# Rotary part of the first block's attention scores: full-height contraction against zero-padded rotary keys held in two reused buffers

A Trainium2 kernel in raw Bass, reviewed for correctness before it was run.

## The reference

~~~python
import math
import jax, jax.numpy as jnp
from jax import lax
import numpy as np
D_MODEL = 2048
BATCH = 1
SEQ = 256
DEPTH = 1
H_A = 8
DQK_A = 128
DV_A = 256
D_A = H_A * DV_A
QK_A = H_A * DQK_A
CHUNK = 64
CONV_K = 4
H_B = 16
D_NOPE = 128
D_ROPE = 64
D_HQK = D_NOPE + D_ROPE
D_VB = 128
D_B = H_B * D_VB
Q_LORA = 512
KV_LORA = 512
Q_BLOCK = 128
ROPE_THETA = 10000.0
EPS = 1e-6
NEG_INF = -1e30
SPLIT_SIZES = (QK_A, QK_A, D_A, D_A, H_A, H_A, D_A, Q_LORA, KV_LORA, D_ROPE, D_B, D_MODEL, D_MODEL)
N_IN = sum(SPLIT_SIZES)
def rms_norm(x, g):
    x32 = x.astype(jnp.float32)
    y = x32 * lax.rsqrt(jnp.mean(x32 * x32, axis=-1, keepdims=True) + EPS)
    return (y * g.astype(jnp.float32)).astype(x.dtype)
def causal_depthwise_conv(x, w):
    s_len = x.shape[1]
    xp = jnp.pad(x, ((0, 0), (CONV_K - 1, 0), (0, 0)))
    out = xp[:, CONV_K - 1:] * w[CONV_K - 1]
    for j in range(CONV_K - 1):
        out = out + xp[:, j:j + s_len] * w[j]
    return out
def rope_tables(positions):
    inv_freq = jnp.exp(-math.log(ROPE_THETA) * jnp.arange(0, D_ROPE, 2, dtype=jnp.float32) / D_ROPE)
    ang = positions.astype(jnp.float32)[..., None] * inv_freq
    return jnp.cos(ang)[:, :, None, :], jnp.sin(ang)[:, :, None, :]
def apply_rope(x, cos, sin):
    x32 = x.astype(jnp.float32)
    x1, x2 = jnp.split(x32, 2, axis=-1)
    return jnp.concatenate([x1 * cos - x2 * sin, x2 * cos + x1 * sin], axis=-1).astype(x.dtype)
def mlstm_chunkwise(q, k, v, i_pre, f_pre):
    b_sz, s_len, n_h, dk = q.shape
    dv = v.shape[-1]
    n_chunks = s_len // CHUNK
    f32 = jnp.float32
    def chunks(t):
        t = t.astype(f32).reshape((b_sz, n_chunks, CHUNK, n_h) + t.shape[3:])
        return jnp.moveaxis(t, (1, 3), (0, 2))
    qc_all = chunks(q) * (dk ** -0.5)
    kc_all = chunks(k)
    vc_all = chunks(v)
    ic_all = chunks(i_pre)
    lf_all = jax.nn.log_sigmoid(chunks(f_pre))
    causal = jnp.tril(jnp.ones((CHUNK, CHUNK), dtype=bool))
    def step(carry, xs):
        c_st, n_st, m_st = carry
        qc, kc, vc, ic, fc = xs
        b = jnp.cumsum(fc, axis=-1)
        g = b[..., -1]
        d = jnp.where(causal, b[..., :, None] - b[..., None, :] + ic[..., None, :], NEG_INF)
        inter = b + m_st[..., None]
        m_i = jnp.maximum(jnp.max(d, axis=-1), inter)
        s = jnp.einsum('bhid,bhjd->bhij', qc, kc) * jnp.exp(d - m_i[..., None])
        decay = jnp.exp(inter - m_i)
        num = jnp.einsum('bhij,bhje->bhie', s, vc) + decay[..., None] * jnp.einsum('bhid,bhde->bhie', qc, c_st)
        den = jnp.sum(s, axis=-1) + decay * jnp.einsum('bhid,bhd->bhi', qc, n_st)
        h = num / jnp.maximum(jnp.abs(den), jnp.exp(-m_i))[..., None]
        w = g[..., None] - b + ic
        m_new = jnp.maximum(g + m_st, jnp.max(w, axis=-1))
        carry_scale = jnp.exp(g + m_st - m_new)
        kw = kc * jnp.exp(w - m_new[..., None])[..., None]
        c_new = carry_scale[..., None, None] * c_st + jnp.einsum('bhjd,bhje->bhde', kw, vc)
        n_new = carry_scale[..., None] * n_st + jnp.sum(kw, axis=-2)
        return (c_new, n_new, m_new), h
    init = (jnp.zeros((b_sz, n_h, dk, dv), f32), jnp.zeros((b_sz, n_h, dk), f32), jnp.zeros((b_sz, n_h), f32))
    _, h_all = lax.scan(step, init, (qc_all, kc_all, vc_all, ic_all, lf_all))
    h_all = jnp.moveaxis(h_all, (0, 2), (1, 3)).reshape(b_sz, s_len, n_h, dv)
    return h_all.astype(v.dtype)
def causal_attention(q, k, v):
    b_sz, s_len, n_h, dq = q.shape
    n_blocks = s_len // Q_BLOCK
    scale = dq ** -0.5
    key_idx = jnp.arange(s_len)
    q_blocks = jnp.moveaxis(q.reshape(b_sz, n_blocks, Q_BLOCK, n_h, dq), 1, 0)
    def one_block(args):
        q_blk, blk_id = args
        q_idx = blk_id * Q_BLOCK + jnp.arange(Q_BLOCK)
        s = jnp.einsum('bqhd,bkhd->bhqk', q_blk, k).astype(jnp.float32) * scale
        s = jnp.where(key_idx[None, :] <= q_idx[:, None], s, NEG_INF)
        p = jax.nn.softmax(s, axis=-1).astype(v.dtype)
        return jnp.einsum('bhqk,bkhd->bqhd', p, v)
    o = lax.map(one_block, (q_blocks, jnp.arange(n_blocks)))
    return jnp.moveaxis(o, 0, 1).reshape(b_sz, s_len, n_h, v.shape[-1])
def hybrid_layer(x, cos, sin, norm_g, w_in, gate_bias, conv_w, mlstm_norm_g, w_a,
                 q_lat_g, kv_lat_g, w_uq, w_ukv, q_norm_g, k_norm_g, w_b, w_out):
    b_sz, s_len, _ = x.shape
    h = rms_norm(x, norm_g)
    proj = jnp.einsum('bsd,dn->bsn', h, w_in)
    offsets = [int(o) for o in np.cumsum(SPLIT_SIZES)[:-1]]
    (q_a, k_a, v_a, o_a, i_a, f_a, z_a, c_q, c_kv, k_r, z_b, g_a, g_b) = jnp.split(proj, offsets, axis=-1)
    qk_a = jax.nn.silu(causal_depthwise_conv(jnp.concatenate([q_a, k_a], axis=-1), conv_w))
    q_a, k_a = jnp.split(qk_a, 2, axis=-1)
    h_a = mlstm_chunkwise(q_a.reshape(b_sz, s_len, H_A, DQK_A),
                          k_a.reshape(b_sz, s_len, H_A, DQK_A),
                          v_a.reshape(b_sz, s_len, H_A, DV_A),
                          i_a + gate_bias[:H_A], f_a + gate_bias[H_A:])
    h_a = rms_norm(h_a, mlstm_norm_g.reshape(H_A, DV_A)).reshape(b_sz, s_len, D_A)
    y_a = jnp.einsum('bsc,cd->bsd', jax.nn.sigmoid(o_a) * h_a * jax.nn.silu(z_a), w_a)
    q_b = jnp.einsum('bsr,rn->bsn', rms_norm(c_q, q_lat_g), w_uq).reshape(b_sz, s_len, H_B, D_HQK)
    kv_b = jnp.einsum('bsr,rn->bsn', rms_norm(c_kv, kv_lat_g), w_ukv).reshape(b_sz, s_len, H_B, D_NOPE + D_VB)
    k_nope, v_b = jnp.split(kv_b, [D_NOPE], axis=-1)
    k_b = jnp.concatenate([k_nope, jnp.broadcast_to(k_r[:, :, None, :], (b_sz, s_len, H_B, D_ROPE))], axis=-1)
    q_b = rms_norm(q_b, q_norm_g)
    k_b = rms_norm(k_b, k_norm_g)
    q_b = jnp.concatenate([q_b[..., :D_NOPE], apply_rope(q_b[..., D_NOPE:], cos, sin)], axis=-1)
    k_b = jnp.concatenate([k_b[..., :D_NOPE], apply_rope(k_b[..., D_NOPE:], cos, sin)], axis=-1)
    o_b = causal_attention(q_b, k_b, v_b).reshape(b_sz, s_len, D_B)
    y_b = jnp.einsum('bsc,cd->bsd', o_b * jax.nn.silu(z_b), w_b)
    y = jax.nn.sigmoid(g_a) * y_a + jax.nn.sigmoid(g_b) * y_b
    return x + jnp.einsum('bsd,de->bse', y, w_out)
def first_inputs(seed: int = 0) -> dict:
    key = jax.random.key(seed)
    ks = jax.random.split(key, 16)
    f32 = jnp.float32
    def nrm(k, shape, scale):
        return jax.random.normal(k, shape, f32) * scale
    x = nrm(ks[0], (BATCH, SEQ, D_MODEL), 1.0)
    positions = (jax.random.randint(ks[1], (BATCH, 1), 0, 1024, dtype=jnp.int32)
                 + jnp.arange(SEQ, dtype=jnp.int32)[None, :])
    norm_g = 1.0 + nrm(ks[2], (DEPTH, D_MODEL), 0.02)
    w_in = nrm(ks[3], (DEPTH, D_MODEL, N_IN), D_MODEL ** -0.5)
    kb1, kb2 = jax.random.split(ks[4])
    gate_bias = jnp.concatenate([nrm(kb1, (DEPTH, H_A), 0.1),
                                 jnp.linspace(3.0, 6.0, H_A, dtype=f32)[None, :] + nrm(kb2, (DEPTH, H_A), 0.1)], axis=-1)
    conv_w = nrm(ks[5], (DEPTH, CONV_K, 2 * QK_A), CONV_K ** -0.5)
    mlstm_norm_g = 1.0 + nrm(ks[6], (DEPTH, D_A), 0.02)
    w_a = nrm(ks[7], (DEPTH, D_A, D_MODEL), D_A ** -0.5)
    q_lat_g = 1.0 + nrm(ks[8], (DEPTH, Q_LORA), 0.02)
    kv_lat_g = 1.0 + nrm(ks[9], (DEPTH, KV_LORA), 0.02)
    w_uq = nrm(ks[10], (DEPTH, Q_LORA, H_B * D_HQK), Q_LORA ** -0.5)
    w_ukv = nrm(ks[11], (DEPTH, KV_LORA, H_B * (D_NOPE + D_VB)), KV_LORA ** -0.5)
    q_norm_g = 1.0 + nrm(ks[12], (DEPTH, D_HQK), 0.02)
    k_norm_g = 1.0 + nrm(ks[13], (DEPTH, D_HQK), 0.02)
    w_b = nrm(ks[14], (DEPTH, D_B, D_MODEL), D_B ** -0.5)
    w_out = nrm(ks[15], (DEPTH, D_MODEL, D_MODEL), D_MODEL ** -0.5)
    return {"x": x, "positions": positions, "norm_g": norm_g, "w_in": w_in, "gate_bias": gate_bias,
            "conv_w": conv_w, "mlstm_norm_g": mlstm_norm_g, "w_a": w_a, "q_lat_g": q_lat_g,
            "kv_lat_g": kv_lat_g, "w_uq": w_uq, "w_ukv": w_ukv, "q_norm_g": q_norm_g,
            "k_norm_g": k_norm_g, "w_b": w_b, "w_out": w_out}
def first_block(x, positions, norm_g, w_in, gate_bias, conv_w, mlstm_norm_g, w_a, q_lat_g,
              kv_lat_g, w_uq, w_ukv, q_norm_g, k_norm_g, w_b, w_out):
    cos, sin = rope_tables(positions)
    for l in range(DEPTH):
        x = hybrid_layer(x, cos, sin, norm_g[l], w_in[l], gate_bias[l], conv_w[l], mlstm_norm_g[l],
                         w_a[l], q_lat_g[l], kv_lat_g[l], w_uq[l], w_ukv[l], q_norm_g[l],
                         k_norm_g[l], w_b[l], w_out[l])
    return x
MIX_WIDTH = D_MODEL
FOURIER_WIDTH = MIX_WIDTH // 2
N_FOURIER_GROUPS = 4
FOURIER_GROUP_DIM = FOURIER_WIDTH // N_FOURIER_GROUPS
ATTN_WIDTH = MIX_WIDTH - FOURIER_WIDTH
HEAD_DIM = 128
N_HEADS = ATTN_WIDTH // HEAD_DIM
WINDOW_DILATIONS = ((128, 1), (512, 4), (2048, 16))
D_FF = 4 * D_MODEL
IN_WIDTH = FOURIER_WIDTH + 3 * ATTN_WIDTH
RMS_EPS = 1e-6
def _rmsnorm(x, g):
    xf = x.astype(jnp.float32)
    inv = lax.rsqrt(jnp.mean(xf * xf, axis=-1, keepdims=True) + RMS_EPS)
    return (xf * inv * g.astype(jnp.float32)).astype(x.dtype)
def _alibi_slopes(n_heads):
    return jnp.asarray(2.0 ** (-8.0 * (np.arange(n_heads) + 1) / n_heads), dtype=jnp.float32)
def _dilated_branch(q, k, v, slopes, dilation, radius):
    B, H, S, Dh = q.shape
    M = S // dilation
    blk = radius
    nb = -(-M // blk)
    Mp = nb * blk
    def to_classes(t):
        return t.reshape(B, H, M, dilation, Dh).transpose(0, 1, 3, 2, 4)
    pad0 = ((0, 0), (0, 0), (0, 0))
    qc = jnp.pad(to_classes(q), pad0 + ((0, Mp - M), (0, 0))).reshape(B, H, dilation, nb, blk, Dh)
    kc = jnp.pad(to_classes(k), pad0 + ((blk, Mp - M + blk), (0, 0))).reshape(B, H, dilation, nb + 2, blk, Dh)
    vc = jnp.pad(to_classes(v), pad0 + ((blk, Mp - M + blk), (0, 0))).reshape(B, H, dilation, nb + 2, blk, Dh)
    kw = jnp.concatenate([kc[:, :, :, :-2], kc[:, :, :, 1:-1], kc[:, :, :, 2:]], axis=4)
    vw = jnp.concatenate([vc[:, :, :, :-2], vc[:, :, :, 1:-1], vc[:, :, :, 2:]], axis=4)
    mq = jnp.arange(nb)[:, None, None] * blk + jnp.arange(blk)[None, :, None]
    mk = jnp.arange(nb)[:, None, None] * blk - blk + jnp.arange(3 * blk)[None, None, :]
    rel = mk - mq
    valid = (jnp.abs(rel) <= radius) & (mk >= 0) & (mk < M)
    dist = (dilation * jnp.abs(rel)).astype(jnp.float32)
    s = jnp.einsum('bhrnqd,bhrnkd->bhrnqk', qc, kw).astype(jnp.float32)
    s = s - slopes[None, :, None, None, None, None] * dist
    s = jnp.where(valid, s, -jnp.inf)
    mx = jnp.max(s, axis=-1, keepdims=True)
    p = jnp.exp(s - mx)
    den = jnp.sum(p, axis=-1)
    o = jnp.einsum('bhrnqk,bhrnkd->bhrnqd', p.astype(v.dtype), vw).astype(jnp.float32) / den[..., None]
    def from_classes(t):
        tail = t.shape[5:]
        t = t.reshape((B, H, dilation, Mp) + tail)[:, :, :, :M]
        t = jnp.moveaxis(t, 2, 3)
        return t.reshape((B, H, S) + tail)
    return from_classes(o), from_classes(mx[..., 0]), from_classes(den)
def _dilated_attention(q, k, v):
    slopes = _alibi_slopes(q.shape[1])
    outs, maxes, dens = [], [], []
    for window, dil in WINDOW_DILATIONS:
        o, m, d = _dilated_branch(q, k, v, slopes, dil, (window // 2) // dil)
        outs.append(o); maxes.append(m); dens.append(d)
    mx = jnp.stack(maxes)
    w = jnp.stack(dens) * jnp.exp(mx - jnp.max(mx, axis=0, keepdims=True))
    o = jnp.sum(w[..., None] * jnp.stack(outs), axis=0) / jnp.sum(w, axis=0)[..., None]
    return o
def _fourier_mix(u, w_f):
    B, S, _ = u.shape
    ug = u.reshape(B, S, N_FOURIER_GROUPS, FOURIER_GROUP_DIM).astype(jnp.float32)
    re = jnp.fft.fft2(ug, axes=(1, 3), norm="ortho").real.astype(u.dtype)
    y = jnp.einsum('bsgc,gce->bsge', re, w_f)
    return y.reshape(B, S, FOURIER_WIDTH)
def second_inputs(seed: int = 0) -> dict:
    key = jax.random.key(seed)
    ks = jax.random.split(key, 10)
    f32 = jnp.float32
    x = jax.random.normal(ks[0], (BATCH, SEQ, D_MODEL), f32)
    norm_mix_g = 1.0 + 0.02 * jax.random.normal(ks[1], (DEPTH, D_MODEL), f32)
    w_in = jax.random.normal(ks[2], (DEPTH, D_MODEL, IN_WIDTH), f32) * D_MODEL ** -0.5
    w_fourier = jax.random.normal(ks[3], (DEPTH, N_FOURIER_GROUPS, FOURIER_GROUP_DIM, FOURIER_GROUP_DIM), f32) * FOURIER_GROUP_DIM ** -0.5
    w_out = jax.random.normal(ks[4], (DEPTH, MIX_WIDTH, D_MODEL), f32) * MIX_WIDTH ** -0.5
    norm_mlp_g = 1.0 + 0.02 * jax.random.normal(ks[5], (DEPTH, D_MODEL), f32)
    w_up = jax.random.normal(ks[6], (DEPTH, D_MODEL, D_FF), f32) * D_MODEL ** -0.5
    w_down = jax.random.normal(ks[7], (DEPTH, D_FF, D_MODEL), f32) * D_FF ** -0.5
    norm_final_g = 1.0 + 0.02 * jax.random.normal(ks[8], (D_MODEL,), f32)
    return {"x": x, "norm_mix_g": norm_mix_g, "w_in": w_in, "w_fourier": w_fourier,
            "w_out": w_out, "norm_mlp_g": norm_mlp_g, "w_up": w_up, "w_down": w_down,
            "norm_final_g": norm_final_g}
def second_block(x, norm_mix_g, w_in, w_fourier, w_out, norm_mlp_g, w_up, w_down, norm_final_g):
    B, S, _ = x.shape
    h = x
    for layer in range(DEPTH):
        u = _rmsnorm(h, norm_mix_g[layer])
        proj = jnp.einsum('bsd,de->bse', u, w_in[layer])
        u_f = proj[..., :FOURIER_WIDTH]
        qkv = proj[..., FOURIER_WIDTH:].reshape(B, S, 3, N_HEADS, HEAD_DIM)
        q = jnp.transpose(qkv[:, :, 0], (0, 2, 1, 3)) * (HEAD_DIM ** -0.5)
        k = jnp.transpose(qkv[:, :, 1], (0, 2, 1, 3))
        v = jnp.transpose(qkv[:, :, 2], (0, 2, 1, 3))
        y_f = _fourier_mix(u_f, w_fourier[layer])
        y_a = _dilated_attention(q, k, v).astype(h.dtype)
        y_a = jnp.transpose(y_a, (0, 2, 1, 3)).reshape(B, S, ATTN_WIDTH)
        y = jnp.concatenate([y_f, y_a], axis=-1)
        h = h + jnp.einsum('bse,ed->bsd', y, w_out[layer])
        u = _rmsnorm(h, norm_mlp_g[layer])
        a = jnp.einsum('bsd,df->bsf', u, w_up[layer])
        a = jnp.square(jax.nn.relu(a))
        h = h + jnp.einsum('bsf,fd->bsd', a, w_down[layer])
    return _rmsnorm(h, norm_final_g)
def setup_inputs(seed=0):
    out = dict(first_inputs(seed))
    for name, value in second_inputs(seed + 1).items():
        if name != "x":
            out[name + "_2"] = value
    return out
def reference(
    x, positions, norm_g, w_in, gate_bias, conv_w, mlstm_norm_g, w_a, q_lat_g, kv_lat_g, w_uq,
    w_ukv, q_norm_g, k_norm_g, w_b, w_out, norm_mix_g_2, w_in_2, w_fourier_2, w_out_2,
    norm_mlp_g_2, w_up_2, w_down_2, norm_final_g_2,
):
    x = first_block(
        x, positions, norm_g, w_in, gate_bias, conv_w, mlstm_norm_g, w_a, q_lat_g, kv_lat_g,
        w_uq, w_ukv, q_norm_g, k_norm_g, w_b, w_out,
    )
    return second_block(
        x, norm_mix_g_2, w_in_2, w_fourier_2, w_out_2, norm_mlp_g_2, w_up_2, w_down_2,
        norm_final_g_2,
    )
_drawn_inputs = setup_inputs
def setup_inputs(seed=0):
    import zlib
    import numpy as np
    out = dict(_drawn_inputs(seed))
    spreads = {}
    factors = {'norm_g': 6.729,
     'mlstm_norm_g': 31.607,
     'q_lat_g': 8.0,
     'kv_lat_g': 8.0,
     'q_norm_g': 8.0,
     'k_norm_g': 8.0,
     'norm_mix_g_2': 19.491,
     'norm_mlp_g_2': 19.856,
     'norm_final_g_2': 7.493}
    for name, (base, spread) in spreads.items():
        noise = np.random.default_rng([zlib.crc32(name.encode()), seed]).standard_normal(out[name].shape)
        drawn = base * np.exp(spread * noise) if base else spread * noise
        out[name] = __import__('jax').numpy.asarray(drawn.astype(out[name].dtype))
    for name, factor in factors.items():
        out[name] = (out[name] * factor).astype(out[name].dtype)
    return out
~~~

## The kernel before

This version passed the check below.

Parts that the change does not touch are left out, as marked.

~~~python
import concourse.bass as bass
from concourse import mybir
from contextlib import ExitStack, contextmanager
import numpy as np
P = 128
TOK, TT = 256, 2
D = 2048
KT = D // P
CW = 512
H_A, DK_A, DV_A = 8, 128, 256
H_B, D_NOPE, D_ROPE, D_HQK = 16, 128, 64, 192
H_2, HD_2 = 8, 128
LORA = 512
FG, FD = 4, 256
N_COS = FD // 2 + 1
N_SLABS = 4
EPS = 1e-6
BIG = 1e30
PIECE = 2 * CW
RING = 4
NORM_FULL = 8
NORM_LORA = 2
NORM_UP = 4
UP_W = 256
UP_CHUNKS = D // UP_W
UNITS = 1 + 4 * (4 + 4 + 8 + 4 + 2 + 8) + 14 + 4 * (4 + 4 + 4) + 4 * 8 + 4 * 4 + 4 * N_SLABS * 8
STEPS = 8
SUM_AT = (1, 2, 3)
PAIRS = 2 * N_SLABS - 1
END_ORDER = (2, 3, 0, 1)
UNITS_MLP = UNITS - N_SLABS * 32
UNITS_IN = 1 + 4 * 6
PAIRS_IN = 7
GROUPS_IN = (1, 4)
SUM_AT_IN = [(2, 5)] + [(3, 5)] * 4 + [(2, 5)] * 2
ORDER_IN = [(0, 2, 1, 3, 5, 4, 6, 7) if at[0] == 2 else (0, 2, 3, 1, 5, 4, 6, 7) for at in SUM_AT_IN]
# ... lines 37 to 40 left out
SUM_UNITS = _sum_units()
SUMS_IN = 2 * PAIRS_IN
# ... lines 43 to 51 left out
WHERE, FIRST_PIECE = _pieces()
PIECES = len(WHERE)
DEEP = FIRST_PIECE[UNITS_MLP]
RING_DEEP = RING + 2
# ... lines 56 to 62 left out
CONSTS = {}
PARAMS = {}
# ... lines 65 to 70 left out
N_CONSTS = _columns(CONSTS, [("ident", 128), ("attn_mask", 384), ("ml_mask", 256)])
EARLY = {}
N_EARLY = _columns(EARLY, [("tri", 128), ("ones", 128), ("inv_freq", 32)])
N_PARAMS = _columns(PARAMS, [("norm_g", 16), ("ml_g", 16), ("q_lat_g", 4), ("kv_lat_g", 4), ("q_nope_g", 1),
                             ("k_nope_g", 1), ("mix_g", 16), ("mlp_g", 16), ("conv_w", 64), ("gate_b", 16),
                             ("q_rope_g", 64), ("k_rope_g", 64)])
LATENT = ("r0", "v0", "r1", "v1", "k0", "v2", "k1", "v3", "k2", "q0", "k3", "q1", "q2", "q3")
# ... lines 78 to 87 left out
LATENT_GROUPS = _latent_groups()
ASIDE = (2, 3, 4)
# ... lines 90 to 110 left out
def build(nc, stream, x_in, consts_in, early_in, params_in, pos_in, dft_in, alibi_in, fg_in, wf_in, z_store, ga_store, gb_store,
          out):
    f32, f32r, i32 = mybir.dt.float32, mybir.dt.float32r, mybir.dt.int32
    ALU, ACT, AX = mybir.AluOpType, mybir.ActivationFunctionType, mybir.AxisListType
    MUL, ADD, SUB, MAX, MIN = ALU.mult, ALU.add, ALU.subtract, ALU.max, ALU.min
    ctx = ExitStack()
    with ctx:
        base = 16512
        K = 1024
# ... lines 120 to 217 left out
        sin = little("sin", [P, TT, 32])
        m_fin = little("m_fin", [P, TOK])
        a_nat = little("a_nat", [P, TT, 8])
        expm = little("expm", [P, TT, 8])
# ... lines 222 to 226 left out
        ss_l = little("ss_l", [P, 2, TT])
        ms_l = little("ms_l", [P, 2, TT])
        inv_l = little("inv_l", [P, 2, TT])
        ml_ss = little("ml_ss", [P, TT])
        ml_r = little("ml_r", [P, TT])
        ml_t = little("ml_t", [P, TT])
        ml_ms = little("ml_ms", [P, TT])
        ml_f = little("ml_f", [P, TT])
        ss_kr = little("ss_kr", [P, TT])
        ss_q = little("ss_q", [P, TT, H_B])
        ss_qr = little("ss_qr", [P, TT, H_B])
        inv_q = little("inv_q", [P, TT, H_B])
        ss_k = little("ss_k", [P, TT, 4])
        inv_k = little("inv_k", [P, TT, 4])
        nmax = little("nmax", [P, 2, TT])
        nb = little("nb", [P, 2, TT])
        den = little("den", [P, 2, TT])
        rden = little("rden", [P, TT])
        ss2 = little("ss2", [P, TT, 4])
        inv2 = little("inv2", [P, TT])
        inv3 = little("inv3", [P, TT])
        inv3_sq = little("inv3_sq", [P, TT])
        inv3_neg = little("inv3_neg", [P, TT])
        inv4 = little("inv4", [P, TT])
        assert base + at * K <= nc.sbuf_usable_end, (at, nc.sbuf_usable_end)
        def psum(name, shape=(P, 512)):
            return ctx.enter_context(nc.psum_tensor(name, list(shape), f32))
        proj_all = psum("proj", (P, 4, 512))
        proj = [proj_all[:, i, :] for i in range(4)]
        tbank = [psum(f"tbank{i}") for i in range(2)]
        bank_a = psum("bank_a")
        bank_b = psum("bank_b")
        parts = (tbank + [bank_a, bank_b], proj)
        parts_in = ([bank_a, bank_b] + tbank, proj)
        x_banks = tbank + [proj[2], proj[3], bank_a, bank_b] + tbank
        ident = cst[:, CONSTS["ident"]]
        def w_sums(i):
            if i < 2 * 5:
                return w_sum_vo[:, i % 2, :]
            return (w_sum_z if i < SUMS_IN else w_sum)[:, i % 2, :]
        def par_c(name, i=0):
            s = PARAMS[name]
            return par[:, s.start + i:s.start + i + 1]
        def sem(name):
            return ctx.enter_context(nc.semaphore(name))
        raw_landed = [sem(f"raw_landed{i}") for i in range(RING)]
        w_rounded = sem("w_rounded")
        w_rest = sem("w_rest")
        w_used = sem("w_used")
        proj_read = sem("proj_read")
        t_done = sem("t_done")
        t_hi = sem("t_hi")
        t_by_act = sem("t_by_act")
        t_by_dve = sem("t_by_dve")
        x_ready = [sem(f"x_ready{i}") for i in range(4)]
# ... lines 282 to 300 left out
        a_ready = sem("a_ready")
        a_row = sem("a_row")
        m_row = sem("m_row")
        m_col = sem("m_col")
        m_sum = sem("m_sum")
        m_exp = sem("m_exp")
        conv_done = sem("conv_done")
        conv_sig = sem("conv_sig")
        qk_ready = sem("qk_ready")
        sig = sem("sig")
        gated = sem("gated")
        z_out = sem("z_out")
        z_full = sem("z_full")
        v_ready = sem("v_ready")
        ml_s = sem("ml_s")
        ml_e = sem("ml_e")
        ml_w = sem("ml_w")
        ml_p = sem("ml_p")
        ml_o = sem("ml_o")
        ml_q = sem("ml_q")
        ml_done = sem("ml_done")
        squared = sem("squared")
        roped = sem("roped")
        k_scaled = sem("k_scaled")
        yb_in = [sem(f"yb_in{i}") for i in range(4)]
        s_done = sem("s_done")
        s_read = sem("s_read")
        b_ready = sem("b_ready")
        p_ready = sem("p_ready")
        o_done = sem("o_done")
        o_read = sem("o_read")
        g_in = [sem("ga_in"), sem("gb_in")]
        x_again = sem("x_again")
        res_ready = sem("res_ready")
        alibi_in_s = sem("alibi_in_s")
        dft_in_s = sem("dft_in_s")
        uf_ready = sem("uf_ready")
        f_g = sem("f_g")
        f_ge = sem("f_ge")
        f_r = sem("f_r")
        f_re = sem("f_re")
        f_y = sem("f_y")
        f_hi = sem("f_hi")
        f_lo = sem("f_lo")
        crossed = sem("crossed")
        up_squared = sem("up_squared")
        m_rounded = sem("m_rounded")
        m_rest = sem("m_rest")
        fg_in_s = sem("fg_in_s")
# ... lines 350 to 362 left out
        GATED_IN = 2 + 8 + 8
# ... lines 364 to 370 left out
        def _(sp):
            ident_cols = CONSTS["ident"]
            sp.dma_start(cst[:, ident_cols], consts_in[:, ident_cols]).then_inc(ident_ready, 16)
            for c in range(4):
                if c == 2:
# ... lines 376 to 380 left out
            for u in range(2, RING):
                sp.dma_start(raw[:, u, :], stream[u]).then_inc(raw_landed[u], 16)
            sp.dma_start(cst[:, ident_cols.stop:], consts_in[:, ident_cols.stop:]).then_inc(cst_ready, 16)
            for u in range(RING, UNITS):
                sp.wait_ge(w_rest, FIRST_PIECE[u - RING] + 2)
# ... lines 386 to 388 left out
            for n, c in ((3, 3), (4, 0)):
                cols = slice(c * CW, (c + 1) * CW)
                sp.wait_ge(out_ready, n)
                sp.dma_start(out_v[:, 1, cols], nat[:, 1, cols]).then_inc(stored, 16)
            sp.wait_ge(stored, 16 * 4)
        @block.gpsimd
        def _(pool):
            pool.dma_start(par[:, :], params_in).then_inc(par_ready, 16)
            pool.dma_start(pos_i[:, :], pos_in).then_inc(pos_ready, 16)
            nc.gpsimd.memset(neg_half[:, :], -0.5).then_inc(pool_init, 1)
            nc.gpsimd.memset(v_a[:, :, :, DV_A:DV_A + 1], 1.0).then_inc(pool_init, 1)
            nc.gpsimd.memset(mrow[:, :, 0:P], 0.0).then_inc(pool_init, 1)
            nc.gpsimd.memset(m_fin[:, :], 0.0).then_inc(pool_init, 1)
            pool.wait_ge(pool_init, 1)
            asked = Tally()
            def power(dst, src, width):
                asked.add()
                pool.wait_ge(pow_asked, asked.at())
                nc.gpsimd.tensor_tensor(dst, src, neg_half[:, 0:width], ALU.pow).then_inc(pow_done, 1)
            flat = lambda ap: ap.rearrange("p a b -> p (a b)")
            power(inv1[:, :], ms1[:, :], TT)
            pool.wait_ge(z_full, 1)
            pool.dma_start(z_store, z1[:, :, :]).then_inc(z_out, 16)
            power(flat(inv_l[:, :, :]), flat(ms_l[:, :, :]), 2 * TT)
            for h in range(4):
                power(ml_f[:, :], ml_ms[:, :], TT)
            pool.wait_ge(z_full, 2)
            pool.dma_start(ga_store, z2[:, :, :]).then_inc(z_out, 16)
            for h in range(4, H_A):
                power(ml_f[:, :], ml_ms[:, :], TT)
                pool.wait_ge(z_full, 3 + h - 4)
                c = slice((h - 4) * CW, (h - 3) * CW)
                pool.dma_start(gb_store[:, :, c], z1[:, :, c]).then_inc(z_out, 16)
            for name in LATENT:
                h = slice(4 * int(name[1]), 4 * int(name[1]) + 4)
                if name[0] == "k":
                    power(flat(inv_k[:, :, :]), flat(ss_k[:, :, :]), TT * 4)
                if name[0] == "q":
                    asked.add()
                    pool.wait_ge(pow_asked, asked.at())
                    nc.gpsimd.tensor_tensor(inv_q[:, :, h], ss_q[:, :, h],
                                            neg_half[:, 0:TT * 4].rearrange("p (t h) -> p t h", t=TT),
                                            ALU.pow).then_inc(pow_done, 1)
            pool.wait_ge(w_used, RING + FIRST_PIECE[1 + 4 * 30 + 14])
            for c in range(4):
                cols = slice(c * CW, (c + 1) * CW)
                pool.dma_start(yb[:, :, cols], z_store[:, :, cols]).then_inc(yb_in[c], 16)
            pool.wait_ge(s_done, H_B)
            pool.dma_start(ga[:, :, :], ga_store).then_inc(g_in[0], 16)
            pool.dma_start(gb[:, :, :], gb_store).then_inc(g_in[1], 16)
            pool.wait_ge(w_used, RING + FIRST_PIECE[1 + 4 * 30 + 14 + 4 * 8] + 1)
            pool.dma_start(yb[:, :, :], x_v).then_inc(x_again, 16)
            pool.wait_ge(gated, GATED_IN + 8)
            pool.dma_start(alibi[:, :, :], alibi_in).then_inc(alibi_in_s, 16)
            pool.dma_start(dft[:, :, :], dft_in).then_inc(dft_in_s, 16)
            pool.dma_start(wf[:, :, :, :], wf_in).then_inc(dft_in_s, 16)
            power(inv2[:, :], ms1[:, :], TT)
            power(inv3[:, :], ms1[:, :], TT)
            pool.wait_ge(w_rest, FIRST_PIECE[SUM_UNITS[-1]] + 4)
            pool.dma_start(fg[:, :], fg_in).then_inc(fg_in_s, 16)
            for t in range(TT):
                power(inv4[:, t:t + 1], ms1[:, t:t + 1], 1)
        @block.tensor
        def _(pe):
            piece, chunk, tr = Tally(), Tally(), Tally()
            by_act, by_dve = Tally(), Tally()
            used = {by_act: t_by_act, by_dve: t_by_dve}
            readers = []
            aside = Tally()
            def group(src, by, n=4):
                if len(readers) > 1:
# ... lines 460 to 547 left out
            def gates_slot(j):
# ... lines 549 to 554 left out
                if j == 2:
# ... lines 556 to 558 left out
                    nc.tensor.matmul(bank_a[:, 8:16], ones, lf[:, 0, :], start=True, stop=False)
                    nc.tensor.matmul(bank_a[:, 8:16], tri, lf[:, 1, :], start=False, stop=True).then_inc(f_sum, 1)
                if j == 3:
                    pe.wait_ge(a_ready, 1)
# ... lines 563 to 577 left out
            for i in range(1, 4):
                project(a_hi, a_lo, slot=lambda j: stg_slot(j, i, at=(1, 3)))
            def product(bank, hi, lo, wh, wl, first=False, end=False):
                nc.tensor.matmul(bank[:, :], hi, wh, start=first, stop=False)
                nc.tensor.matmul(bank[:, :], hi, wl, start=False, stop=False)
                return nc.tensor.matmul(bank[:, :], lo, wh, start=False, stop=end)
            def weights(ahead, half):
                s = place_of(piece.n + ahead)
                cols = slice(half * CW, (half + 1) * CW)
                return hi_places[s][:, cols], lo_places[s][:, cols]
            def plain_step(kt, whole, hi, lo, first=False):
                for h in range(2):
                    pe.wait_ge(w_rest, piece.at(1))
# ... lines 591 to 656 left out
            def mlstm_slot(h):
                def slot(j):
                    if h == 0:
                        stg_slot(j, 6)
                    if j == 1:
                        if h == 0:
                            pe.wait_ge(qk_ready, 8)
                            pe.wait_ge(m_row, 1)
                        wait(pe, ml_done, h)
                        q, k = qk_t[:, h, :], qk_t[:, H_A + h, :]
                        nc.tensor.matmul(bank_a[:, 0:TOK], k[:, 0:P], q, start=True, stop=True)
                        nc.tensor.matmul(bank_a[:, TOK:TOK + P], k[:, P:TOK], q[:, P:TOK], start=True, stop=True)
                        nc.tensor.matmul(bank_b[:, 0:TOK], cst[:, h:h + 1].to_broadcast([P, P]), m_fin[:, :],
                                         start=True, stop=True).then_inc(ml_s, 1)
                    if j == 4:
# ... lines 672 to 676 left out
                        nc.tensor.matmul(bank_b[:, 0:DV_A + 1], pt[:, 0:P], v_a[:, 0, h, :], start=True, stop=True)
                        nc.tensor.matmul(bank_a[:, 0:DV_A + 1], pt[:, P:2 * P], v_a[:, 0, h, :], start=True, stop=False)
                        nc.tensor.matmul(bank_a[:, 0:DV_A + 1], pt[:, 2 * P:3 * P], v_a[:, 1, h, :], start=False,
                                         stop=True).then_inc(ml_o, 1)
                return slot
            for h in range(H_A):
                project(a_hi, a_lo, slot=mlstm_slot(h))
            a_first = []
            def latent_slot(c, j):
                for kind, m, part in LATENT_GROUPS[c, j]:
                    if kind == "r":
                        if part == 0:
                            pe.wait_ge(roped, m + 1)
                        group(from_nat(roped_of[m], part), by_act)
                    elif kind == "q":
                        if part == 0:
                            pe.wait_ge(proj_read, 2 * chunk.n)
                        group(from_nat(x_of[f"q{m}"], part), by_act)
                    elif kind == "k":
                        if part == 0:
                            pe.wait_ge(k_scaled, m + 1)
                        group(from_nat(x_of[f"k{m}"], part) if part < 2 else from_nat(shared_of[m], 0), by_act)
                    else:
                        if part == 0:
                            a_first.append(by_dve.n)
                        (group_aside if part in ASIDE else lambda src: group(src, by_dve))(from_nat(nat, part))
            pe.wait_ge(ml_done, H_A)
            def scores_b(h):
                wait(pe, s_read, h)
                r = slice(64 * (h % 2), 64 * (h % 2) + 64)
                tiles = ((0, P, 0), (1, TOK, P))
                for t, keys, to in tiles:
                    nc.tensor.matmul(bank_a[:, to:to + keys], qn_t[:, h, t * P:(t + 1) * P], kn_t[:, h, 0:keys],
                                     start=(t == 0), stop=False)
                for t, keys, to in tiles:
                    last = nc.tensor.matmul(bank_a[:, to:to + keys], qr_t[r, h // 2, t * P:(t + 1) * P],
                                            kr_t[r, h // 2, 0:keys], start=False, stop=(t == TT - 1))
                last.then_inc(s_done, 1)
            def probs_b(h):
                pe.wait_ge(p_ready, h + 1)
                group(lambda b: stg[:, h % 2, b * P:(b + 1) * P], by_act, n=3)
                return by_act.n
            def values_b(h, n):
                pe.wait_ge(t_by_act, n)
                if h == 0:
                    pe.wait_ge(t_by_dve, asides[-1])
                wait(pe, o_read, h)
                pt = stg2[:, h % 2, 0:384]
                v0, v1 = v_b[:, 0, h * P:(h + 1) * P], v_b[:, 1, h * P:(h + 1) * P]
                nc.tensor.matmul(bank_b[:, 0:P], pt[:, 0:P], v0, start=True, stop=True)
                nc.tensor.matmul(bank_b[:, P:2 * P], pt[:, P:2 * P], v0, start=True, stop=False)
                nc.tensor.matmul(bank_b[:, P:2 * P], pt[:, 2 * P:3 * P], v1, start=False, stop=True).then_inc(o_done, 1)
            t_of = {}
            def heads_b(n):
                h, odd = divmod(n, 2)
                if odd and h >= 0:
                    if h == 0:
                        pe.wait_ge(proj_read, 2 * 45)
                    values_b(h, t_of[h])
                if not odd:
                    if h >= 0:
                        t_of[h] = probs_b(h)
                    if h + 1 < H_B:
                        scores_b(h + 1)
            for c, name in enumerate(LATENT):
# ... lines 742 to 769 left out
            def scores_2(h):
                wait(pe, s_read, H_B + h)
                if h == 0:
                    pe.wait_ge(t_by_act, by_act.n)
                for t in range(TT):
                    last = nc.tensor.matmul(bank_a[:, t * TOK:(t + 1) * TOK], q2_t[:, h, t * P:(t + 1) * P], k2_t[:, h, :],
                                            start=True, stop=True)
                last.then_inc(s_done, 1)
            def probs_2(h):
                pe.wait_ge(p_ready, H_B + h + 1)
                group(lambda b: stg[:, h % 2, b * P:(b + 1) * P], by_act)
                return by_act.n
            def values_2(h, n):
                pe.wait_ge(t_by_act, n)
                wait(pe, o_read, H_B + h)
                pt = stg2[:, h % 2, :]
                for t in range(TT):
# ... lines 787 to 804 left out
            for c in range(2):
                def slot(j, c=c):
                    heads_2(8 * c + j)
                    if c and j >= 5:
                        pe.wait_ge(o_read, H_B + 2 * (j - 5) + 2)
                        group(from_nat(y2, j - 5), by_dve)
                project(a_hi, a_lo, slot=slot)
# ... lines 812 to 818 left out
            def channels_dft(g):
                pe.wait_ge(f_ge, g + 1)
                wait(pe, f_re, g)
                if g == 0:
                    pe.wait_ge(s_read, H_B + H_2)
                for c2 in range(2):
                    for part, ks in enumerate((slice(0, N_COS), slice(N_COS, FD))):
# ... lines 826 to 831 left out
            def fourier_map(g):
                pe.wait_ge(f_re, g + 1)
                wait(pe, f_lo, g)
                if g == 0:
                    pe.wait_ge(o_read, H_B + H_2)
                for e2 in range(2):
                    for c2 in range(2):
# ... lines 839 to 951 left out
        def _(act):
            piece, done, chunk, tr, seq = Tally(), Tally(), Tally(), Tally(), Tally()
            sums = Tally()
            A = nc.scalar.activation
# ... lines 956 to 959 left out
            def split(n=1):
                for _ in range(n):
# ... lines 962 to 974 left out
                    s = place_of(piece.n) if piece.reg is None else piece.n % RING
                    A(hi_places[s][:, 0:width], src, ACT.Copy).then_inc(w_rounded, 1)
                    piece.add()
            def pieces(n=NORM_FULL, slot=None, ahead=True):
# ... lines 979 to 1016 left out
            done.add(2)
            A(stg2[:, 0, 0:TOK], banks()[0][:, 0:TOK], ACT.Copy).then_inc(proj_read, 2)
            def exp_slot(j):
                if j == 1:
# ... lines 1021 to 1040 left out
            def round_x_sums(i):
                act.wait_ge(ms_summed, i + 1)
                A(xs_hi[:, i, :, :], xs[:, :, :], ACT.Copy).then_inc(ms_rounded, 1)
            def k_slot(j, i):
                conv_slot(j)
# ... lines 1046 to 1080 left out
            def pair_in(p):
                for step in range(STEPS):
                    def slot(j):
# ... lines 1084 to 1089 left out
                        if step == SUM_AT_IN[p][-1] + 1 and j == 0:
                            act.wait_ge(w_used, done.at(RING))
                            if p >= 5:
                                act.wait_ge(gated, tiles.at(2))
                            A(joined[:, 0, :], parts_in[1 - p % 2][0][:, :], ACT.Copy).then_inc(m_copied, 1)
                    pieces(4 if step in SUM_AT_IN[p] else 2, slot=slot)
                chunk.add(2)
            for i in range(2):
                pieces(slot=conv_slot if i == 0 else None)
                for t, b in enumerate(banks()):
                    A(v_columns(t, i), b[:, :].rearrange("p (h d) -> p h d", h=2), ACT.Copy,
                      scale=inv1[:, t:t + 1]).then_inc(proj_read, 1)
            for p in range(PAIRS_IN):
                pair_in(p)
            for i in range(2):
# ... lines 1105 to 1113 left out
                for t in range(TT):
                    square_sum(stg2[:, t, :], stg[:, t, :], ss_l[:, i, t:t + 1])
            for h in range(H_A):
                def slot(j, h=h):
                    if h == 0 and 1 <= j <= 2:
                        high(lat_hi, 2 + 2 * j, "kv_lat_g", 2 * (j - 1))
                    if j == 1:
                        act.wait_ge(ml_e, 2 * h + 2)
                        A(stg2[:, 0, 0:384], stg2[:, 0, 0:384], ACT.Exp, scale=-1.0).then_inc(ml_w, 1)
                    if j == 4:
                        act.wait_ge(ml_o, h + 1)
                        for t, b in enumerate((bank_b, bank_a)):
                            A(stg[:, t, 0:DV_A], b[:, 0:DV_A], ACT.Square, accum_out=ml_ss[:, t:t + 1]).then_inc(ml_q, 1)
                pieces(slot=slot)
                dst = z2 if h < 4 else z1
                if h == 0:
                    act.wait_ge(z_out, 16)
                for t, b in enumerate(banks()):
                    last = A(dst[:, t, (h % 4) * CW:(h % 4 + 1) * CW], b[:, :], ACT.Copy, scale=inv1[:, t:t + 1])
                    last.then_inc(proj_read, 1)
                if h >= 3:
                    act.wait_ge(proj_read, chunk.at() * 2)
                    act.sem_inc(z_full, 1)
            inv_cq, inv_ckv = inv_l[:, 0, :], inv_l[:, 1, :]
            def out_group(dst, scale=None):
                b = transposed()
                src = b[:, :]
                if scale is None:
                    A(dst.rearrange("p a b -> p (a b)"), src, ACT.Copy).then_inc(t_by_act, 1)
                else:
                    A(dst.rearrange("p a b -> p (a b)"), src, ACT.Copy, scale=scale).then_inc(t_by_act, 1)
            act.wait_ge(pow_done, 2)
            act.wait_ge(ml_done, H_A)
            def latent_slot(c, j):
                for kind, m, part in LATENT_GROUPS[c, j]:
                    f = 4 * m + 2 * part
                    if kind == "r":
                        out_group(qr_t[:, f:f + 2, :])
                    elif kind == "q":
                        out_group(qn_t[:, f:f + 2, :], par_c("q_nope_g"))
                    elif kind == "k" and part < 2:
                        out_group(kn_t[:, f:f + 2, :], par_c("k_nope_g"))
                    elif kind == "k":
                        out_group(kr_t[:, 2 * m:2 * m + 2, :])
                    else:
                        if part in (4, 6):
                            act.wait_ge(squared, 6 if part == 4 else 10)
                        high(a_hi, 2 * part, "ml_g", 2 * part, [bank_b] if part in ASIDE else tbank)
                        aside.add(part in ASIDE)
            def turn_tail(j, g=None):
                if 1 <= j <= 6:
                    high(a_hi, 2 * (j - 1), g, 2 * (j - 1))
            def turn_head(j, g=None):
                if 2 <= j <= 3:
                    high(a_hi, 2 * (j + 4), g, 2 * (j + 4))
            def heads_b(n):
                h, odd = divmod(n, 2)
                if not odd and h >= 0:
                    b = transposed()
                    wait(act, o_done, h - 1)
                    A(stg2[:, h % 2, 0:384], b[:, 0:384], ACT.Copy).then_inc(t_by_act, 1)
                if odd and h + 1 < H_B:
                    h += 1
                    act.wait_ge(b_ready, h + 1)
                    s = stg[:, h % 2, :]
                    A(s[:, 0:P], s[:, 0:P], ACT.Exp, bias=nb[:, h % 2, 0:1], scale=inv_q[:, 0, h:h + 1],
                      accum_out=den[:, h % 2, 0:1])
                    A(s[:, P:384], s[:, P:384], ACT.Exp, bias=nb[:, h % 2, 1:2], scale=inv_q[:, 1, h:h + 1],
                      accum_out=den[:, h % 2, 1:2]).then_inc(p_ready, 1)
            def squares(c):
                if c < 0 or LATENT[c][0] in "vq":
                    return
                name, t0 = LATENT[c], 2 * ((chunk.n - 1) % 2)
                before = sum(other[0] != "v" for other in LATENT[:c])
                wait(act, squared, before - 1)
                for t in range(TT):
                    A(squares_of[name][:, t, :], proj[t0 + t][:, :], ACT.Square,
                      scale=(inv_cq if name[0] in "rq" else inv_ckv)[:, t:t + 1]).then_inc(proj_read, 1)
            for c, name in enumerate(LATENT):
                def slot(j, c=c):
                    if j == 0:
                        squares(c - 1)
                    latent_slot(c, j)
                    if c == 13:
                        heads_b(j - 2)
                pieces(NORM_LORA, slot=slot)
                act.wait_ge(proj_read, chunk.n * 2)
                if name[0] == "v":
                    m = int(name[1])
                    if m == 0:
                        act.wait_ge(z_out, 16 * 6)
                    A(v_b[:, 1, m * CW:(m + 1) * CW], banks()[1][:, :], ACT.Copy, scale=inv_ckv[:, 1:2]).then_inc(proj_read, 1)
                    continue
                if name == "q3":
                    act.wait_ge(squared, 8)
                for t, b in enumerate(banks()):
                    last = A(x_of[name][:, t, :], b[:, :], ACT.Copy, scale=(inv_cq if name[0] in "rq" else inv_ckv)[:, t:t + 1])
                    if name[0] == "q":
                        last.then_inc(proj_read, 1)
            assert chunk.n == 45, chunk.n
            for c in range(4):
                def slot(j, c=c):
                    if c == 0:
                        latent_slot(14, j)
                    heads_b(8 * c + j)
                    if c == 3:
                        turn_tail(j)
                pieces(slot=slot)
                for t, b in enumerate(banks()):
                    A(nat[:, t, c * CW:(c + 1) * CW], b[:, :], ACT.Copy).then_inc(proj_read, 1)
            act.wait_ge(g_in[0], 16)
            act.wait_ge(g_in[1], 16)
# ... lines 1226 to 1266 left out
            def heads_2(n):
                h, odd = divmod(n, 2)
                if not odd and h >= 0:
                    b = transposed()
                    wait(act, o_done, H_B + h - 1)
                    A(stg2[:, h % 2, :], b[:, :], ACT.Copy).then_inc(t_by_act, 1)
                if odd and h + 1 < H_2:
                    h += 1
                    act.wait_ge(b_ready, H_B + h + 1)
                    s = stg[:, h % 2, :]
                    for t in range(TT):
# ... lines 1278 to 1280 left out
            for i in range(2):
# ... lines 1282 to 1289 left out
                for t, b in enumerate(banks()):
                    A(v2[:, t, i * CW:(i + 1) * CW], b[:, :], ACT.Copy, scale=inv2[:, t:t + 1]).then_inc(proj_read, 1)
            for c in range(2):
                def slot(j, c=c):
# ... lines 1294 to 1300 left out
                for t, b in enumerate(banks()):
                    A(uf[:, t, c * CW:(c + 1) * CW], b[:, :], ACT.Copy, scale=inv2[:, t:t + 1]).then_inc(proj_read, 1)
            split()
            high(a_hi, 4)
            def dft_out(g):
                wait(act, f_r, g - 1)
                act.wait_ge(f_g, g + 1)
                A(g_sb[:, g % 2, :, :].rearrange("p a b -> p (a b)"), proj[g][:, :], ACT.Copy, scale=1.0 / FD).then_inc(f_ge, 1)
            def mapped(g):
                act.wait_ge(f_y, g + 1)
                A(a_hi[:, 8 + 2 * g:10 + 2 * g, :], bank_b[:, :].rearrange("p (a b) -> p a b", a=2),
                  ACT.Copy).then_inc(f_hi, 1)
            def last_maps(j):
                if j < 2:
# ... lines 1315 to 1334 left out
            def round_hidden(c):
                act.wait_ge(up_squared, up.at(c + 1))
                A(m_hi[:, 2 * c:2 * c + 2, :].rearrange("p a b -> p (a b)"), stg2[:, c % 2, :],
                  ACT.Copy).then_inc(m_rounded, 1)
            def round_sums(i):
                act.wait_ge(ms_summed, ms_sums.at(i + 1))
                A(ms_hi[:, i, :, :], ms[:, :, :], ACT.Copy).then_inc(ms_rounded, 1)
            def chunk_squares(c):
                for t in range(TT):
                    square_sum(stg2[:, t, :], nat[:, t, c * CW:(c + 1) * CW], ss2[:, t, c:c + 1])
            def pair(q):
                for step in range(STEPS):
                    def slot(j):
                        if q % 2 == 0 and step == 0 and j == 0:
                            round_hidden(UP_CHUNKS - 1)
                        if step == SUM_AT[-1] + 1 and j == 0:
# ... lines 1351 to 1353 left out
                            else:
                                act.wait_ge(proj_read, chunk.at() * 2)
                            A(stg[:, 0, :], parts[1 - q % 2][0][:, :], ACT.Copy).then_inc(m_copied, 1)
                    pieces(4 if step in SUM_AT else 2, slot=slot)
            up, ms_sums = Tally(), Tally()
            ms_sums.add(len(GROUPS_IN))
            split(RING_DEEP - RING)
            for n in range(N_SLABS):
                for c in range(UP_CHUNKS):
# ... lines 1363 to 1377 left out
                    b = proj_all[:, 2 * (chunk.n % 2):2 * (chunk.n % 2) + 2, TOK:2 * TOK]
                    A(stg[:, c % 2, :].rearrange("p (f t) -> p f t", f=2), b, ACT.Copy).then_inc(crossed, 1)
                    chunk.add()
                pair(2 * n)
# ... lines 1382 to 1398 left out
            cols = slice(CW, 3 * CW)
            A(nat[:, 1, cols], nat[:, 1, cols], ACT.Copy, scale=inv4[:, 1:2]).then_inc(out_ready_act, 1)
            act.wait_ge(out_ready_act, 1)
            act.dma_start(out_v[:, 1, cols], nat[:, 1, cols]).then_inc(stored, 16)
        @block.vector
        def _(dve):
            piece, done, chunk, tr, seq, his = (Tally() for _ in range(6))
            V = nc.vector
# ... lines 1407 to 1512 left out
            def gates_slot(j):
# ... lines 1514 to 1537 left out
                if j == 5:
                    dve.wait_ge(pool_init, 4)
                    V.tensor_scalar(m_fin[0:8, :], mrow[:, 0, P:P + TOK], 0.0, None, MAX).then_inc(m_row, 1)
                if j == 7:
                    dve.wait_ge(m_col, 1)
# ... lines 1543 to 1691 left out
            for h in range(H_A):
                def slot(j, h=h):
# ... lines 1694 to 1705 left out
                    if j == 2:
                        dve.wait_ge(ml_w, h + 1)
                        V.scalar_tensor_tensor(pt, bank_a[:, 0:384], DK_A ** -0.5, e, MUL, MUL).then_inc(ml_p, 1)
                    if j == 4:
                        dve.wait_ge(ml_q, 2 * h + 2)
# ... lines 1711 to 1723 left out
                    if j == 5:
                        dve.wait_ge(pow_done, 3 + h)
                        chain(V.tensor_tensor(ml_r[:, :], ml_f[:, :], ml_r[:, :], MUL))
                        for t, b in enumerate((bank_b, bank_a)):
                            o = nat[:, t, h * DV_A:(h + 1) * DV_A]
                            last = V.scalar_tensor_tensor(o, b[:, 0:DV_A], ml_r[:, t:t + 1], o, MUL, MUL)
                        last.then_inc(ml_done, 1)
                pieces(slot=slot)
                chunk.add()
# ... lines 1733 to 1815 left out
            def heads_b(n):
                h, odd = divmod(n, 2)
                if not odd:
# ... lines 1819 to 1825 left out
                    if h > 1:
                        dve.wait_ge(o_done, h - 1)
                    V.tensor_tensor(s, bank_a[:, 0:384], cst[:, CONSTS["attn_mask"]], ADD).then_inc(s_read, 1)
                    dve.wait_ge(s_read, h + 1)
                    V.tensor_reduce(nmax[:, h % 2, 0:1], s[:, 0:P], AX.X, MAX, negate=True).then_inc(dve_seq, 1)
# ... lines 1831 to 1905 left out
            def heads_2(n):
                h, odd = divmod(n, 2)
                if not odd:
# ... lines 1909 to 1918 left out
                    if h > 1:
                        dve.wait_ge(o_done, n - 1)
                    V.scalar_tensor_tensor(s, bank_a[:, :], HD_2 ** -0.5, alibi[:, h, :], MUL, ADD).then_inc(s_read, 1)
                    dve.wait_ge(s_read, n + 1)
                    V.tensor_reduce(nmax[:, h % 2, :], s.rearrange("p (t k) -> p t k", t=2), AX.X, MAX,
# ... lines 1924 to 2183 left out
def kernel(**inputs):
# ... lines 2185 to 2202 left out
    ap = {n: nc.dram_tensor(n, a.shape, mybir.dt.from_np(a.dtype), kind="ExternalInput").ap() for n, a in arrays.items()}
    stores = [nc.dram_tensor(n, (P, TT, D), f32, kind="Internal").ap() for n in ("z_store", "ga_store", "gb_store")]
    out = nc.dram_tensor("out", (TOK, D), f32, kind="ExternalOutput").ap()
# ... lines 2206 to 2209 left out
~~~

## The change

The rotary half of each MLA head's scores used a 64-row matmul, on the upper or lower half of the partitions according to the head's parity. This version contracts over all 128 rows instead. The query operand holds two heads, and the key operand is a copy in which the other head's 64 rows are zero. Two dead buffers, `m_fin` for even heads and the `ml_mask` columns of `cst` for odd heads, hold the padded keys. ScalarE fills them two heads ahead, and Pool clears the half of the mask that must be zero.

~~~diff
--- before.py
+++ after.py
@@ -247,8 +247,9 @@
         inv3 = little("inv3", [P, TT])
         inv3_sq = little("inv3_sq", [P, TT])
         inv3_neg = little("inv3_neg", [P, TT])
         inv4 = little("inv4", [P, TT])
+        k_rot = (m_fin[:, :], cst[:, CONSTS["ml_mask"]])
         assert base + at * K <= nc.sbuf_usable_end, (at, nc.sbuf_usable_end)
         def psum(name, shape=(P, 512)):
             return ctx.enter_context(nc.psum_tensor(name, list(shape), f32))
         proj_all = psum("proj", (P, 4, 512))
@@ -321,8 +322,10 @@
         ml_done = sem("ml_done")
         squared = sem("squared")
         roped = sem("roped")
         k_scaled = sem("k_scaled")
+        k_rot_clear = sem("k_rot_clear")
+        k_rot_ready = sem("k_rot_ready")
         yb_in = [sem(f"yb_in{i}") for i in range(4)]
         s_done = sem("s_done")
         s_read = sem("s_read")
         b_ready = sem("b_ready")
@@ -418,8 +421,11 @@
                 power(ml_f[:, :], ml_ms[:, :], TT)
                 pool.wait_ge(z_full, 3 + h - 4)
                 c = slice((h - 4) * CW, (h - 3) * CW)
                 pool.dma_start(gb_store[:, :, c], z1[:, :, c]).then_inc(z_out, 16)
+            pool.wait_ge(ml_done, H_A)
+            nc.gpsimd.memset(k_rot[1][0:64, :], 0.0).then_inc(k_rot_clear, 1)
+            pool.wait_ge(k_rot_clear, 1)
             for name in LATENT:
                 h = slice(4 * int(name[1]), 4 * int(name[1]) + 4)
                 if name[0] == "k":
                     power(flat(inv_k[:, :, :]), flat(ss_k[:, :, :]), TT * 4)
@@ -702,16 +708,18 @@
                         (group_aside if part in ASIDE else lambda src: group(src, by_dve))(from_nat(nat, part))
             pe.wait_ge(ml_done, H_A)
             def scores_b(h):
                 wait(pe, s_read, h)
-                r = slice(64 * (h % 2), 64 * (h % 2) + 64)
+                if h == 0:
+                    pe.wait_ge(k_rot_clear, 1)
+                pe.wait_ge(k_rot_ready, h + 1)
                 tiles = ((0, P, 0), (1, TOK, P))
                 for t, keys, to in tiles:
                     nc.tensor.matmul(bank_a[:, to:to + keys], qn_t[:, h, t * P:(t + 1) * P], kn_t[:, h, 0:keys],
                                      start=(t == 0), stop=False)
                 for t, keys, to in tiles:
-                    last = nc.tensor.matmul(bank_a[:, to:to + keys], qr_t[r, h // 2, t * P:(t + 1) * P],
-                                            kr_t[r, h // 2, 0:keys], start=False, stop=(t == TT - 1))
+                    last = nc.tensor.matmul(bank_a[:, to:to + keys], qr_t[:, h // 2, t * P:(t + 1) * P],
+                                            k_rot[h % 2][:, 0:keys], start=False, stop=(t == TT - 1))
                 last.then_inc(s_done, 1)
             def probs_b(h):
                 pe.wait_ge(p_ready, h + 1)
                 group(lambda b: stg[:, h % 2, b * P:(b + 1) * P], by_act, n=3)
@@ -1134,10 +1142,12 @@
                 if h >= 3:
                     act.wait_ge(proj_read, chunk.at() * 2)
                     act.sem_inc(z_full, 1)
             inv_cq, inv_ckv = inv_l[:, 0, :], inv_l[:, 1, :]
+            copied = Tally()
             def out_group(dst, scale=None):
                 b = transposed()
+                copied.add()
                 src = b[:, :]
                 if scale is None:
                     A(dst.rearrange("p a b -> p (a b)"), src, ACT.Copy).then_inc(t_by_act, 1)
                 else:
@@ -1165,13 +1175,19 @@
                     high(a_hi, 2 * (j - 1), g, 2 * (j - 1))
             def turn_head(j, g=None):
                 if 2 <= j <= 3:
                     high(a_hi, 2 * (j + 4), g, 2 * (j + 4))
+            def place_key(h):
+                if h < H_B:
+                    act.wait_ge(t_by_act, copied.at())
+                    r = slice(64 * (h % 2), 64 * (h % 2) + 64)
+                    A(k_rot[h % 2][r, :], kr_t[r, h // 2, :], ACT.Copy).then_inc(k_rot_ready, 1)
             def heads_b(n):
                 h, odd = divmod(n, 2)
                 if not odd and h >= 0:
                     b = transposed()
                     wait(act, o_done, h - 1)
+                    copied.add()
                     A(stg2[:, h % 2, 0:384], b[:, 0:384], ACT.Copy).then_inc(t_by_act, 1)
                 if odd and h + 1 < H_B:
                     h += 1
                     act.wait_ge(b_ready, h + 1)
@@ -1179,8 +1195,9 @@
                     A(s[:, 0:P], s[:, 0:P], ACT.Exp, bias=nb[:, h % 2, 0:1], scale=inv_q[:, 0, h:h + 1],
                       accum_out=den[:, h % 2, 0:1])
                     A(s[:, P:384], s[:, P:384], ACT.Exp, bias=nb[:, h % 2, 1:2], scale=inv_q[:, 1, h:h + 1],
                       accum_out=den[:, h % 2, 1:2]).then_inc(p_ready, 1)
+                    place_key(h + 2)
             def squares(c):
                 if c < 0 or LATENT[c][0] in "vq":
                     return
                 name, t0 = LATENT[c], 2 * ((chunk.n - 1) % 2)
@@ -1193,8 +1210,11 @@
                 def slot(j, c=c):
                     if j == 0:
                         squares(c - 1)
                     latent_slot(c, j)
+                    if c == 11 and j == 0:
+                        place_key(0)
+                        place_key(1)
                     if c == 13:
                         heads_b(j - 2)
                 pieces(NORM_LORA, slot=slot)
                 act.wait_ge(proj_read, chunk.n * 2)
~~~

## The check

The check is the build for the chip, then a run in the instruction-level simulator with its race detector on. The run must end, and the outputs must be finite and agree with the reference within bounds. The ways it can end:

A. it passes
B. a data race: two accesses to the same memory (SBUF, PSUM or DRAM) that nothing orders, a PSUM bank conflict among them
C. a semaphore race: a wait that different increments can meet, or an increment or clear that is not ordered with a wait and can change what the wait sees
D. deadlock or hang: instructions wait on each other for ever, whether the build finds the cycle, the simulator stops, or the run times out
E. NaN or inf turns up in an output or on the way
F. wrong values: finite, but they differ from the reference by more than the check allows
G. a read of memory that was never written or still holds another tile's data, or an access out of bounds
H. the build refuses the kernel: no space, an operand or instruction that the hardware rules do not allow, or a check of the builder such as low-precision accumulation
I. the chip stops the program with an error

## The review, before the run

**Algebra.** `qr_t[:, h // 2, ...]` holds heads 2i and 2i+1 on partitions 0-63 and 64-127. `k_rot[h % 2]` carries head h's rows in `r` and zeros elsewhere, so the sum equals the old 64-row product. Each `qr_t` block is written whole by `out_group(qr_t[:, f:f + 2, :])`, so the extra rows read are finite.

**Zero halves.** For even heads, rows 64-127 of `m_fin` come from the opening `memset(m_fin[:, :], 0.0)`. The visible later write touches only `m_fin[0:8, :]`, and rows 0-63 are all replaced by the 64x256 copy. For odd heads, Pool clears rows 0-63 and ScalarE replaces rows 64-127. These are disjoint partitions, so the two writes need no mutual order. PE waits for both through `k_rot_clear` at h == 0 and `k_rot_ready`.

**Old contents still in use.** PE's last read of `m_fin` is the broadcast matmul of head 7, which itself carries `ml_s`. The mask must have been read by DVE while it formed head 7's exponent. `ml_done` reaches 8 only after the later steps of that head. Pool waits `pool.wait_ge(ml_done, H_A)`, and ScalarE has the same wait before its latent section. The constants DMA is ordered through the earlier consumers.

**Counts of `k_rot_ready`.** `place_key(0)` and `place_key(1)` give 1 and 2. The odd slot for head h then runs `place_key(h + 2)`, guarded by `h < H_B`, for 16 in total. `scores_b(h)` needs h+1. PE issues `scores_b(h + 1)` in slot 2h, while ScalarE issued its key in slot 2h-3, so there is slack and no cycle. With two slots per latent chunk, c == 13 gives n = -2 and -1, and the next loop continues at 0.

**Overwriting a key in use.** `place_key(h + 2)` writes the buffer that `scores_b(h)` read. It follows `act.wait_ge(b_ready, h + 1)`, which DVE raises after reading the scores, and those follow `s_done` on the last rotary matmul. That closes the reuse.

**ScalarE reading its own output.** `kr_t` is written by ScalarE and read by ScalarE, so a semaphore is needed. `act.wait_ge(t_by_act, copied.at())` supplies it. `copied` is raised once per `out_group` and once per even `heads_b` slot with `h >= 0`, and each of those instructions increments `t_by_act` once. It cannot overcount, so it cannot hang. If an elided part had raised `t_by_act` earlier, the wait would be weak. The `kr_t` group would still be ordered through the PE's wait on bank readers and the next `t_done`.

**Least trusted place.** `place_key(0)` runs at `c == 11 and j == 0`. The third group of k0 must already have been copied into `kr_t[:, 0:2, :]`, and the `_latent_groups` schedule is not shown. k0 is chunk 4, its squares run at chunk 5, and k1, k2 and k3 follow at 6, 8 and 10. Three groups for k0 fit well before chunk 11. Later keys have more room: k1 is first needed at n = 3 and k3 at n = 19.

**Lifetime of `kr_t` and `qr_t`.** Keys are now read earlier than before, and that read precedes `s_done` through `k_rot_ready`. Any overwriter that waited for the scores still waits long enough.

**Pool order.** The new wait stands after head 7's power and its `z_full` wait. Head 7's `ml_done` depends only on that power, so there is no circular wait.

**PSUM and types.** The start and stop flags and output columns are unchanged. `m_fin` and `cst` already meet in one matmul, and the attention path appears to be plain fp32, so mixed operand types are unlikely. No SBUF is added, and two semaphores fit on the visible count.

**Residual doubt.** An elided alias of `m_fin` or `ml_mask`, or an elided late reader, would break this. Nothing shown suggests one.

Chances: A 84%, B 6%, C 1%, D 2%, E 1%, F 2%, G 2%, H 2%, I 0%.

Forecast: A

## The result

The version passed the check. It also gave the right result on a Trainium2 chip.

## An earlier try

An earlier version of this change failed with a data race:

~~~text
RaceCondition: Serialization hazard (Pool instruction with Q7 core 0 writing SBUF partitions 64-79 then Pool instruction with Q7 core 4 writing SBUF partitions 64-79): the earlier instruction is Pool instruction #28 and engine Pool is only synchronized with Pool instructions through #26 when the current instruction issues; two Q7 cores both reading, or both writing, the same 16 SBUF partitions at the same time can corrupt data and hang the Pool engine (seen on trn2 hardware). Make the Pool engine wait for the earlier instruction's completion before it issues the current one.
Earlier instruction:
I-937 :  PL Memset wait:S[ml_done]>=8 out=[dt.float32@m_fin_132_set+16384:[[256, 64], [1, 256]]] mode=Const constant=0 
Current instruction:
I-940 :  PL TensorTensor wait:S[pow_asked]>=11 out=[dt.float32@inv_k_153_set:[[8, 128], [1, 8]]] in=[dt.float32@ss_k_152_set:[[8, 128], [1, 8]], dt.float32@neg_half_127_set:[[32, 128], [1, 8]]] op=AluOpType.pow  update:S[pow_done]++1
~~~

From that version to this one:

~~~diff
--- before.py
+++ after.py
@@ -417,20 +417,20 @@
                 power(ml_f[:, :], ml_ms[:, :], TT)
             pool.wait_ge(z_full, 2)
             pool.dma_start(ga_store, z2[:, :, :]).then_inc(z_out, 16)
             for h in range(4, H_A):
                 power(ml_f[:, :], ml_ms[:, :], TT)
                 pool.wait_ge(z_full, 3 + h - 4)
                 c = slice((h - 4) * CW, (h - 3) * CW)
                 pool.dma_start(gb_store[:, :, c], z1[:, :, c]).then_inc(z_out, 16)
             pool.wait_ge(ml_done, H_A)
-            nc.gpsimd.memset(k_rot[0][64:P, :], 0.0)
             nc.gpsimd.memset(k_rot[1][0:64, :], 0.0).then_inc(k_rot_clear, 1)
+            pool.wait_ge(k_rot_clear, 1)
             for name in LATENT:
                 h = slice(4 * int(name[1]), 4 * int(name[1]) + 4)
                 if name[0] == "k":
                     power(flat(inv_k[:, :, :]), flat(ss_k[:, :, :]), TT * 4)
                 if name[0] == "q":
                     asked.add()
                     pool.wait_ge(pow_asked, asked.at())
                     nc.gpsimd.tensor_tensor(inv_q[:, :, h], ss_q[:, :, h],
                                             neg_half[:, 0:TT * 4].rearrange("p (t h) -> p t h", t=TT),
~~~

## Which parts matter

Each of these was run through the same check:

- the change without its part at lines 706 to 713 (from `r = slice(64 * (h % 2), 64 * (h % 2) + 64)`) of the kernel before: passed the check

## Why

The version holds because the two zero halves are zero by different means, each key buffer is filled by ScalarE ahead of PE's reads, and Pool issues nothing that overlaps its new memset.

**Pool.** The earlier try decides the risk here. It also ran `nc.gpsimd.memset(k_rot[0][64:P, :], 0.0)`, with no wait before the powers. The tool named that memset as the earlier instruction: Q7 core 0 wrote partitions 64-79, and the power into `inv_k`, whose core 4 writes the same 64-79, could issue while the memset ran.

The Trainium skill's GPSIMD page says that consecutive Pool instructions are no barrier between the cores. The `pow_asked` wait did not help, because it says nothing of the memset's completion.

The repair drops that memset and adds `pool.wait_ge(k_rot_clear, 1)` after the one that stays. The wait completes the clear before the next power. The two repairs were not run apart. By the tool's numbering a memset from partition 0 would keep each core on its own partitions, so the wait may not be needed (not run).

**Even buffer.** The dropped memset was redundant. `memset(m_fin[:, :], 0.0)` clears all 128 rows at the start, and the later write shown, `V.tensor_scalar(m_fin[0:8, :], ...)`, stays in rows 0-7. `place_key` then replaces rows 0-63 for every even head, so rows 64-127 stay zero.

**Odd buffer.** Rows 0-63 held mask columns and must be cleared. PE waits for `k_rot_clear` once, before head 0. PE runs in order, so head 1, the first reader of that buffer, is covered too. Without the clear, mask values would multiply the other head's query rows and the odd heads' scores would be wrong (not run).

**Old readers.** The last use of `m_fin` shown is the broadcast matmul of the last mLSTM head. Pool has `pool.wait_ge(ml_done, H_A)`, and ScalarE waits for the same count before its latent loop. The Pool wait closes no cycle. Powers 3 to 10 serve the eight heads, DVE's last need in those heads is `3 + h` = 10, and the tool shows the next power asking for 11. All ten stand before the new wait in Pool's code.

**Counts.** `place_key(0)` and `place_key(1)` run at c == 11. The slot for head h places h + 2, and `h < H_B` stops at 15. That makes 16 increments against waits of 1 to 16.

**Reuse.** Key h + 2 overwrites the buffer that head h's scores read. It stands after `act.wait_ge(b_ready, h + 1)`. DVE reads `bank_a` for head h into `s` before it takes that head's maximum. The line that raises `b_ready` is left out, but ScalarE's exponential reads that `s` right after the wait, so the scores must be finished by then.

**Reading `kr_t`.** ScalarE wrote it itself, so `act.wait_ge(t_by_act, copied.at())` orders copy and read. Each `copied.add()` is matched by one increment in the lines shown.

**The run with the matmul part left out.** It passed. With PE back on 64 rows of `kr_t` and its two new waits gone, nothing shown reads the padded keys. It shows that the fills and the clear harm nothing that the check sees. It also shows that the full-height matmul was not needed to pass. It says nothing of whether the padding is right; the pass of the whole change, in the simulator and on the chip, supports that.

The evidence does not show when the k groups reach `kr_t`, nor every reader of the mask. The pass of the whole check, race detector included, covers these for the run made.

## On a chip

The version also gave the right result on a Trainium2 chip, so the simulator's pass was borne out there. One such result does not prove that no timing can disturb it, and nothing shown tells whether the 64-row form was wrong on the chip. The Pool hazard of the earlier try is one that the tool message says was seen on trn2 hardware.

## The review in hindsight

The forecast of a pass was right. A step that carries much of it is "Zero halves": it found that the opening memset already covers `m_fin` rows 64-127, that the visible later write stays in rows 0-7, and that Pool and ScalarE touch disjoint rows of the mask. The count of 16 keys was also worked with numbers that agree with the code. The reuse argument through `b_ready` fits the lines shown, though the line that raises `b_ready` is left out.

One real gap remains. "Pool order" asked only whether the new wait could close a cycle. It never asked what orders the new memset against the next Pool instruction, and it did not mention `pool.wait_ge(k_rot_clear, 1)`, the line that answers this. That is the place where the earlier try failed. A full-partition power follows a 64-partition memset on the same engine, and this was visible in the diff. A version without the wait and with a memset starting at partition 64 could have passed the same review.

The ScalarE paragraph's fallback through "the next `t_done`" was asserted without being traced.

## What to carry to other kernels

When a Pool instruction covers only part of the partitions, check the Pool instructions before and after it even if they write different tensors: the Q7 cores can meet on the same 16 partitions, and a wait on a semaphore that does not depend on the earlier instruction's completion does not separate them. Give the earlier instruction an increment and make Pool wait for it before the later one, or remove the instruction if it is not needed. Before clearing a reused buffer, check whether an earlier memset and the later writes already leave the needed part at zero; here one of the two clears could go.
